# A change to a kernel

A Trainium2 kernel in raw Bass. Each change is traced through the code before it is run; then its result is given, and at the end why.

## The inputs

From the reference program:

~~~python
D_MODEL = 1024
BATCH = 1
SEQ = 256
DEPTH = 2
N_NSA_HEADS = 8
N_NSA_KV = 2
NSA_GROUP = N_NSA_HEADS // N_NSA_KV
N_SB_HEADS = 4
N_FOX_HEADS = 4
HEAD_DIM = D_MODEL // (N_NSA_HEADS + N_SB_HEADS + N_FOX_HEADS)
MIX_WIDTH = (N_NSA_HEADS + N_SB_HEADS + N_FOX_HEADS) * HEAD_DIM
ROPE_DIM = HEAD_DIM // 4
ROPE_THETA = 500000.0
CMP_BLOCK = 32
CMP_STRIDE = 16
CMP_HIDDEN = HEAD_DIM
SEL_BLOCK = 64
SEL_TOPK = 16
WINDOW = 512
Q_BLOCK = 128
SEL_Q_BLOCK = 32
MEM_LEN = 256
N_MEM_HEADS = 4
MEM_HEAD_DIM = 64
D_FF = 2816
CONV_WIDTH = 3
EPS = 1e-6
NSA_Q = N_NSA_HEADS * HEAD_DIM
NSA_KV = N_NSA_KV * HEAD_DIM
NSA_GATES = 3 * N_NSA_HEADS
SB_W = N_SB_HEADS * HEAD_DIM
FOX_W = N_FOX_HEADS * HEAD_DIM
IN_COLS = NSA_Q + 6 * NSA_KV + NSA_GATES + 3 * SB_W + 3 * FOX_W + N_FOX_HEADS
GRID_W = 64
CTX_LEN = 256
N_MIXERS = 2
RET_HEADS = 4
RET_QK_DIM = D_MODEL // RET_HEADS
RET_V_DIM = 2 * D_MODEL // RET_HEADS
RET_CHUNK = 128
DECAY_EXP_FWD = 5.0
DECAY_EXP_BWD = 5.5
def setup_inputs(seed=0):
    out = dict(first_inputs(seed))
    for name, value in second_inputs(seed + 1).items():
        if name != "x":
            out[name + "_2"] = value
    return out
def setup_inputs(seed=0):
    import zlib
    import numpy as np
    out = dict(_drawn_inputs(seed))
    spreads = {}
    factors = {'norm_mix': 3.144,
     'b_forget': 3.522,
     'cmp_pe_k': 8.0,
     'norm_cross': 8.0,
     'norm_mem': 8.0,
     'conv_b': 4.748,
     'norm_mix_2': 3.9,
     'norm_ffn_2': 6.535,
     'final_norm_2': 2.715}
    for name, (base, spread) in spreads.items():
        noise = np.random.default_rng([zlib.crc32(name.encode()), seed]).standard_normal(out[name].shape)
        drawn = base * np.exp(spread * noise) if base else spread * noise
        out[name] = __import__('jax').numpy.asarray(drawn.astype(out[name].dtype))
    for name, factor in factors.items():
        out[name] = (out[name] * factor).astype(out[name].dtype)
    return out
~~~

## The kernel

This version passes the check below. Parts that the changes do not touch are left out, as marked.

~~~python
import numpy as np
from contextlib import ExitStack
import concourse.bass as bass
from concourse import mybir
S = 256
D = 1024
KB = D // 128
DEPTH = 2
DH = 64
D_FF = 2816
FB = D_FF // 128
NC_BLK = 16
N_CMP = 15
CMP_L = 32
IN_COLS = 2844
EPS = 1e-6
NEG = -1e30
PIECE = 1024
# ... lines 19 to 46 stand in the diff
    return _v[0] - n
V_MIX = _take(2 * KB)
V_CROSS = _take(2 * KB)
V_MEM = _take(2 * KB)
V_FFN = _take(2 * KB)
V_CW = _take(DEPTH * 2 * FB * 3)
# ... lines 53 to 60 stand in the diff
V_CW2 = _take(3 * KB)
V_FINAL = _take(KB)
V_FINAL1 = _take(KB)
NV = _v[0]
_v[0] = 0
C_ID = _take(128)
C_ONES = _take(128)
# ... lines 68 to 76 left out
NCONST = _v[0]
def constants():
    c = np.zeros((128, NCONST), np.float32)
    p = np.arange(128)[:, None]
    f = np.arange(128)[None, :]
    c[:, C_ID:C_ID + 128] = p == f
    c[:, C_ONES:C_ONES + 128] = 1
    c[:, C_ROT:C_ROT + 128] = (-1.0 * ((f % 64 < 8) & (p == f + 8)) + 1.0 * ((f % 64 >= 8) & (f % 64 < 16) & (p == f - 8)))
    c[:, C_TRI:C_TRI + 128] = p <= f
    c[:, C_NTRI:C_NTRI + 128] = -1.0 * (p >= f)
    c[:, C_NONE:C_NONE + 128] = -1
    c[:, C_MQK:C_MQK + 128] = np.where(f > p, NEG, 0)
    c[:, C_MKQ:C_MKQ + 128] = np.where(p >= f, NEG, 0)
    for qt in range(2):
        n = np.arange(NC_BLK)[None, :]
        ok = (n < N_CMP) & (16 * n + CMP_L - 1 <= qt * 128 + p)
        c[:, C_CMP + qt * NC_BLK:C_CMP + (qt + 1) * NC_BLK] = np.where(ok, 0, NEG)
    for j in range(4):
        for g in range(2):
            c[:, C_BM + 2 * j + g] = (np.arange(128) // NC_BLK == g * 4 + j) & (np.arange(128) % NC_BLK < N_CMP)
    c[:, C_EPS] = EPS
    return c
def rope_first():
    inv = 500000.0 ** (-np.arange(8, dtype=np.float64) / 8)
    ang = inv[:, None] * np.arange(S)[None, :]
    cos, sin = np.ones((64, S)), np.zeros((64, S))
    cos[0:8], cos[8:16], sin[0:8], sin[8:16] = np.cos(ang), np.cos(ang), np.sin(ang), np.sin(ang)
    t = np.stack([np.concatenate([a, a]) for a in (cos, sin)], 1)
    return np.ascontiguousarray(t.astype(np.float32))
def rope_second():
    inv = 10000.0 ** (-np.arange(64, dtype=np.float64) / 64)
    t = np.arange(S)
    out = np.zeros((128, 4, S))
    for half, pos in enumerate((t // 64, t % 64)):
        ang = inv[:, None] * pos[None, :]
        out[:, half] = np.concatenate([np.cos(ang)] * 2)
        out[:, 2 + half] = np.concatenate([np.sin(ang)] * 2)
    p, f = np.arange(128)[:, None], np.arange(128)[None, :]
    rot = -1.0 * (p == f + 64) + 1.0 * (p == f - 64)
    return np.ascontiguousarray(np.concatenate([rot, out.reshape(128, -1)], 1).astype(np.float32))
def decays():
    out = np.zeros((RET_HEADS, 128, 4, S))
    i = np.arange(S)[None, :]
    j = np.arange(S)[:, None]
    for h in range(RET_HEADS):
        lf, lb = np.log1p(-2.0 ** (-5.0 - h)), np.log1p(-2.0 ** (-5.5 - h))
        own = np.where(i >= j, np.exp(np.maximum(i - j, 0) * lf), 0) + np.where(j >= i, np.exp(np.maximum(j - i, 0) * lb), 0)
        ctx = np.exp((i + 1.0 + S - 1 - j) * lf) + np.exp((S - i + j) * lb)
        out[h] = np.concatenate([own, ctx]).reshape(4, 128, S).transpose(1, 0, 2)
    return np.ascontiguousarray(out.astype(np.float32))
class Chain:
    def __init__(self, eng, sem):
        self.eng, self.sem, self.n, self.i, self.per = eng, sem, 0, None, 0
    def value(self):
        return self.n if self.i is None else self.i * self.per + self.n
    def link(self, ins):
        ins.then_inc(self.sem, 1)
        self.n += 1
        self.eng.wait_ge(self.sem, self.value())
    def enter(self, i, per):
        self.i, self.per, self.n_in = i, per, self.n
# ... lines 138 to 144 stand in the diff
    ctx = ExitStack()
    with ctx:
        def sb(name, shape, dt=F32):
            return ctx.enter_context(nc.sbuf_tensor(name, shape, dt))
        def sem(name):
            return ctx.enter_context(nc.semaphore(name))
        ring = sb("ring", [128, RING, PIECE])
# ... lines 152 to 160 left out
        vecs = sb("vecs", [128, NV])
        const = sb("const", [128, NCONST])
# ... lines 163 to 169 stand in the diff
        gates = sb("gates", [128, 2, 24])
        fu = sb("fu", [128, 2, 4])
# ... lines 172 to 174 left out
        CC = sb("CC", [128, S])
        w2bd = sb("w2bd", [128, 2, 128])
# ... lines 177 to 196 stand in the diff
        arena_at = nc.sbuf_base
        sb("arena", [128, ARENA // 4])
        def at(name, shape, kb, dt=F32):
            return nc.alloc_sbuf_tensor_at(name, shape, dt, offset=arena_at + kb * 1024)
        P = at("P", [128, 22, S], 0)
# ... lines 202 to 218 stand in the diff
        acc = [ctx.enter_context(nc.psum_tensor(f"acc{i}", [128, 512], F32)) for i in range(4)]
        proj = [ctx.enter_context(nc.psum_tensor(f"proj{i}", [128, 512], F32)) for i in range(2)]
        ob = [ctx.enter_context(nc.psum_tensor(f"ob{i}", [128, 512], F32)) for i in range(2)]
        misc = ob[1]
        ident = const[:, C_ID:C_ID + 128]
        ones = const[:, C_ONES:C_ONES + 128]
        eps = const[:, C_EPS:C_EPS + 1]
        in_x, in_mem, in_vec, in_const, in_ctx = (sem(n) for n in ("in_x", "in_mem", "in_vec", "in_const", "in_ctx"))
        in_rope1, in_rope2, in_gw, in_w1, in_w2 = (sem(n) for n in ("in_rope1", "in_rope2", "in_gw", "in_w1", "in_w2"))
        in_decay = [sem("in_decay0"), sem("in_decay1")]
        arrived = [sem(f"arrived{r}") for r in range(RING)]
        loaded = sem("loaded")
        consumed = sem("consumed")
        wh_ready = sem("wh_ready")
        mm_done = sem("mm_done")
# ... lines 234 to 238 left out
        setup_a, setup_v, setup_p = sem("setup_a"), sem("setup_v"), sem("setup_p")
        gwh_ready, gwl_ready, gate_mm, gates_ready, fa_ready, fl_ready, fw_ready, cc_mm, cc_ready = (
            sem(n) for n in ("gwh_ready", "gwl_ready", "gate_mm", "gates_ready", "fa_ready", "fl_ready", "fw_ready", "cc_mm", "cc_ready"))
        rope_mm, cos_done, rope_done = sem("rope_mm"), sem("cos_done"), sem("rope_done")
        turn_mm, turned = sem("turn_mm"), sem("turned")
        kb_ready, hid_mm, hid_ready, cmp_mm, kc_ready, vc_ready = (
            sem(n) for n in ("kb_ready", "hid_mm", "hid_ready", "cmp_mm", "kc_ready", "vc_ready"))
        cs_mm, cs_ready, ce_ready, pc_ready, pct_mm, pct_ready = (
            sem(n) for n in ("cs_mm", "cs_ready", "ce_ready", "pc_ready", "pct_mm", "pct_ready"))
        sc_ready, max_ready, exp_ready, p_ready, t_mm, pt_ready, pv_done = (
            sem(n) for n in ("sc_ready", "max_ready", "exp_ready", "p_ready", "t_mm", "pt_ready", "pv_done"))
        ln_ready, sp_ready, cut_ready = (sem(n) for n in ("ln_ready", "sp_ready", "cut_ready"))
# ... lines 251 to 258 stand in the diff
        block = ctx.enter_context(nc.Block())
        def units_first():
            out = []
            for j in range(4):
                for g in range(2):
                    for branch in (1, 2):
                        out.append(dict(kind="soft", b=j, g=g, q=P[64 * g:64 * g + 64, j, :],
                                        k=P[64 * g:64 * g + 64, 8 + branch, :], v=2 * (branch - 1),
                                        gate=(g * 4 + j) * 3 + branch, first=False))
# ... lines 268 to 277 left out
        def finish(units):
            for n, u in enumerate(units):
                u["ends"] = n + 1 == len(units) or units[n + 1]["b"] != u["b"]
                u["starts"] = n == 0 or units[n - 1]["b"] != u["b"]
# ... lines 282 to 287 stand in the diff
        VMEM = {"full": Vm}
        def loop(eng, steps, step, chain=None, per=0, peel=False):
            if peel:
# ... lines 291 to 329 left out
        def _(act):
            A = nc.scalar.activation
            chain = Chain(act, a_chain)
# ... lines 333 to 336 left out
            def weights(k, evac=None, per=0, peel=False, before=None, tail=None):
                st = TABLE[k]
                def step(i, last):
                    for s in range(2):
                        if last and s == 1 and tail:
                            tail()
                        act.wait_ge(mm_done, i * 2 + (st["p0"] + s + 1))
                        if before:
                            before(i, s)
                        if not last:
                            split(next_piece(st, i, s), s)
                        elif k + 1 < len(TABLE):
                            split(TABLE[k + 1]["r0"] + s, s)
                        if evac:
                            evac(i, s)
                loop(act, st["steps"], step, chain, per, peel)
                if evac:
                    n["q"] += st["steps"]
# ... lines 355 to 357 left out
            def copy_to(dst, scale=1.0):
                def evac(i, s):
# ... lines 360 to 372 left out
            def norm(src, shift=None, sel=0, final=False, squared=False, ahead=None, ahead_wait=None):
                m = n["norm"]
                if not squared:
                    for kb in range(KB):
                        square(src, m, kb)
                act.wait_ge(sq_used, 8 * m + 8)
                A(rms[:], misc[:, 0:S], ACT.Sqrt, bias=eps, scale=1.0 / D).then_inc(rms_ready, 1)
                n["norm"] += 1
                if final:
                    return
                m = n["split"]
                n["split"] += 1
                for kb in range(KB):
                    act.wait_ge(t_ready, 8 * m + kb + 1)
                    A(AH[:, kb, sel, :], scr2[:, kb % 4, :], ACT.Identity,
                      bias=0.0 if shift is None else shift[:, kb:kb + 1]).then_inc(nh_ready, 1)
                    if kb == 0 and ahead_wait:
                        ahead_wait()
                    if ahead is not None:
                        square(ahead, n["norm"], kb)
            def x_is(count):
                act.wait_ge(x_ready, count)
            def attend(units):
                u0, U = n["u"], len(units)
                def exps(v):
# ... lines 398 to 410 left out
                    for qt, (c, w) in enumerate(((0, 256), (256, 256)) if un["kind"] == "full" else ((0, 128), (128, 256))):
                        ins = A(scr1[:, 2 * (u % 2):2 * (u % 2) + 2, :].rearrange("p a n -> p (a n)")[:, c:c + w],
                                acc[u % 2][:, c:c + w], ACT.Exp, bias=nmax[:, u % 2, qt:qt + 1],
                                accum_out=sums[:, u % 2, qt:qt + 1])
# ... lines 415 to 440 left out
            act.wait_ge(in_const, 16)
            A(identb[:], ident, ACT.Copy)
# ... lines 443 to 449 stand in the diff
                else:
                    act.wait_ge(in_x, 16)
                    split(0, 0)
                    split(1, 1)
            for i in range(DEPTH):
                k0 = i * len(FIRST)
                if i:
                    act.wait_ge(nl_ready, 8 * n["norm"])
                    act.dma_start(memT[:], memT_d).then_inc(in_mem, 16)
                act.wait_ge(in_mem, 16 * (i + 1))
                norm(memT, sel=1, ahead=x, ahead_wait=x_there)
# ... lines 461 to 520 left out
                def up(step, s):
# ... lines 522 to 526 left out
                    cb = vecs[:, bass.ds(V_CB + i * 2 * FB + j, 1)]
# ... lines 528 to 530 left out
                    if s == 1:
                        act.wait_ge(bank_free[0], step + (n["q"] + 2))
                        A(cv[:, 0, :], cv[:, 0, :], ACT.Silu).then_inc(silu_ready, 1)
# ... lines 534 to 538 left out
                upper(FB - 1, n["pair"] + FB)
                n["pair"] += FB
                weights(k0 + 7, tail=squares(2) if i == DEPTH - 1 else None)
# ... lines 542 to 548 stand in the diff
                        A(cv[:, 0, :], proj[0][:, 0:S], ACT.Silu).then_inc(bank_free[0], 1)
# ... lines 550 to 552 left out
                act.preload_act_table(ACT.Silu)
                weights(k, swiglu)
                weights(k + 1, tail=squares(1))
# ... lines 556 to 567 stand in the diff
                A(G2[:, i * 2 + s, :], proj[s][:, 0:S], ACT.Silu).then_inc(bank_free[s], 1)
            act.preload_act_table(ACT.Silu)
            weights(K + 1, gate)
            def keys(i, s):
                A(K2[:, i * 2 + s, :], proj[s][:], ACT.Copy, scale=256 ** -0.5).then_inc(bank_free[s], 1)
            weights(K + 2, keys)
            def values(i, s):
                act.wait_ge(turn_mm, i * 2 + (4 * DEPTH + s - 1))
                A(scr1[:, 2 * s:2 * s + 2, :].rearrange("p a n -> p (a n)"), proj[s][:], ACT.Copy).then_inc(bank_free[s], 1)
            weights(K + 3, values)
            act.wait_ge(rope_done, 2 * DEPTH + 8)
            act.dma_start(D2[:, 0, :], decay_d[0]).then_inc(in_decay[0], 16)
            for h in range(RET_HEADS):
                if h + 1 < RET_HEADS:
                    if h:
                        act.wait_ge(ret_w, 2 * h)
                    act.dma_start(D2[:, (h + 1) % 2, :], decay_d[h + 1]).then_inc(in_decay[(h + 1) % 2], 16)
                o = ob if h % 2 == 0 else proj
                for b in range(2):
                    act.wait_ge(ret_o, h + 1)
                    A(scr2[:, 2 * b:2 * b + 2, :].rearrange("p a n -> p (a n)"), o[b][:], ACT.Square).then_inc(ret_sq, 1)
                act.wait_ge(ret_ms, h + 1)
                A(rms[:], acc[2][:, 0:S], ACT.Sqrt, bias=eps, scale=1.0 / 512).then_inc(ret_rms, 1)
                act.wait_ge(ret_t, h + 1)
                A(AH[:, 2 * h:2 * h + 2, :, :].rearrange("p a b n -> p (a b) n"), G2[:, 4 * h:4 * h + 4, :], ACT.Copy).then_inc(ret_h, 1)
# ... lines 593 to 599 stand in the diff
                    act.wait_ge(bank_free[1], i + (q + 1))
                    A(cv[:, 0, :], proj[0][:, 0:S], ACT.Copy).then_inc(bank_free[0], 1)
            weights(K + 7, conv_in)
            q2 = n["q"]
            act.wait_ge(bank_free[1], q2 + 1)
            def conv_gate(i, s):
                A(cv[:, s, :], CU[:, i * 2 + s, 1:S + 1], ACT.Copy,
                  scale=vecs[:, bass.ds(i * 2 + (V_CW2 + KB + s), 1)]).then_inc(tap_ready, 1)
# ... lines 608 to 616 left out
        def _(dve):
            V = nc.vector
            chain = Chain(dve, v_chain)
            n = dict(norm=0, split=0, q=0, u=0, soft=0, stick=0, o=0, tap=0, pair=0, gated=0, x=0, bank=0)
            def split(r, p, s):
                dve.wait_ge(wh_ready, p + 1)
                V.tensor_tensor(WL[:, s, :], ring[:, r % RING, :], WH[:, s, :].bitcast(F32), ALU.subtract).then_inc(consumed, 1)
# ... lines 624 to 636 stand in the diff
                    dve.wait_ge(bank_done, n["bank"])
                    if gate is None:
                        V.tensor_tensor(x[:, 2 * b:2 * b + 2, :], x[:, 2 * b:2 * b + 2, :],
                                        acc[b][:].rearrange("p (a n) -> p a n", a=2), ALU.add).then_inc(x_ready, 1)
                        n["x"] += 1
                        continue
                    for kb in (2 * b, 2 * b + 1):
                        V.scalar_tensor_tensor(out=x[:, kb, :], in0=acc[b][:, kb % 2 * S:kb % 2 * S + S], scalar=gate[:, kb:kb + 1],
# ... lines 645 to 655 stand in the diff
                    for s in range(2):
                        if last and s == 1 and into_x:
                            residual(gate)
                        if before:
                            dve.wait_ge(mm_done, i * 2 + (st["p0"] + s + 1))
                            before(i, s)
                        if not last:
                            split(next_piece(st, i, s), i * 2 + (st["p0"] + 2 + s), s)
                        elif k + 1 < len(TABLE):
                            split(TABLE[k + 1]["r0"] + s, TABLE[k + 1]["p0"] + s, s)
                        if evac:
                            if not before:
                                dve.wait_ge(mm_done, i * 2 + (st["p0"] + s + 1))
# ... lines 669 to 687 stand in the diff
                dve.wait_ge(fh_ready, count)
                V.tensor_tensor(FL[:, step, :], prod[:], FH[:, step, :].bitcast(F32), ALU.subtract).then_inc(fl2_ready, 1)
            def norm(src, gain, sel=0, shift=None, final=None):
# ... lines 691 to 718 left out
            def attend(units):
# ... lines 720 to 723 left out
                def first(v):
# ... lines 725 to 747 left out
                            ins = V.tensor_scalar(p, p, r, gates[:, qt, un["gate"]:un["gate"] + 1], ALU.mult, ALU.mult)
# ... lines 749 to 769 left out
            dve.sem_inc(bank_free[1], 1)
            dve.wait_ge(in_vec, 16)
            dve.wait_ge(in_const, 16)
            for i in range(DEPTH):
                k0 = i * len(FIRST)
# ... lines 775 to 779 left out
                    dve.wait_ge(in_x, 16)
# ... lines 781 to 791 stand in the diff
                chain.link(V.tensor_tensor(fu[:], misc[:, 0:56].rearrange("p (t c) -> p t c", t=2)[:, :, 24:28],
                                           vecs[:, V_BF + 4 * i:V_BF + 4 * i + 4].unsqueeze(1).to_broadcast([128, 2, 4]), ALU.add))
                V.scalar_tensor_tensor(out=fa[:], in0=fu[:], scalar=-1.0, in1=fu[:], op0=ALU.mult, op1=ALU.max).then_inc(fa_ready, 1)
                dve.wait_ge(fl_ready, i + 1)
                chain.link(V.scalar_tensor_tensor(out=fw[:, :, 32:36], in0=fu[:], scalar=0.0, in1=fl[:], op0=ALU.min, op1=ALU.subtract))
                V.tensor_scalar(fw[:, :, 0:4], fw[:, :, 32:36], -1.0, None, ALU.mult).then_inc(fw_ready, 1)
                for part, (b0, nb, banks) in enumerate(((0, 4, (0, 1)), (8, 3, (2, 3)))):
                    dve.wait_ge(rope_mm, 2 * i + part + 1)
                    for c, bank in enumerate(banks):
                        w = min(2, nb - 2 * c)
                        V.tensor_tensor(scr1[:, 2 * c:2 * c + w, :], acc[bank][:, 0:w * S].rearrange("p (a n) -> p a n", a=w),
                                        rope1[:, 1, :].unsqueeze(1).to_broadcast([128, w, S]), ALU.mult).then_inc(v_chain, 1)
                        chain.n += 1
                    dve.wait_ge(v_chain, chain.n)
# ... lines 806 to 811 stand in the diff
                                const[:, C_BM:C_BM + 8].rearrange("p (j g) -> p j g", g=2).unsqueeze(3).to_broadcast([128, 4, 2, 64]),
                                ALU.mult).then_inc(vc_ready, 1)
# ... lines 814 to 821 left out
                V.tensor_tensor(cs[:], cs[:], cmx[:].unsqueeze(3).to_broadcast([128, 2, 8, NC_BLK]), ALU.subtract).then_inc(cs_ready, 1)
                dve.wait_ge(ce_ready, i + 1)
                chain.link(V.tensor_reduce(cmx[:], cs[:], AX.X, ALU.add))
                chain.link(V.tensor_scalar(cmx[:], cmx[:], 1e-30, None, ALU.max))
                chain.link(V.reciprocal(cmx[:], cmx[:]))
# ... lines 827 to 833 stand in the diff
                attend(units_memory())
                weights(k0 + 5, into_x=True)
                norm(x, vecs[:, V_FFN + i * KB:V_FFN + (i + 1) * KB])
                def up(step, s):
# ... lines 838 to 842 left out
                    V.scalar_tensor_tensor(out=cv[:, s, 2:S], in0=proj[s][:, 0:S - 2], scalar=vecs[:, bass.ds(j + cw, 1)],
                                           in1=cv[:, s, 2:S], op0=ALU.mult, op1=ALU.add).then_inc(bank_free[s], 1)
                    if s == 1:
# ... lines 846 to 849 left out
                        V.tensor_tensor(prod[:], cv[:, 0, :], cv[:, 1, :], ALU.mult).then_inc(prod_ready, 1)
# ... lines 851 to 854 left out
                dve.wait_ge(prod_ready, n["pair"] + FB)
                lower(FB - 1, n["gated"] + FB)
# ... lines 857 to 879 stand in the diff
                    if s == 0:
# ... lines 881 to 883 left out
                    V.tensor_tensor(prod[:], cv[:, 0, :], proj[1][:, 0:S], ALU.mult).then_inc(bank_free[1], 1)
                def swiglu(step, s):
                    if s == 1:
# ... lines 887 to 896 stand in the diff
            n["q"] += 4 + 8 + 4
            st = TABLE[K + 3]
            def turned_out(i, s, m):
                dve.wait_ge(turn_mm, m)
                V.tensor_copy(V2[:, :, bass.ds(i * 256 + s * 128, 128)], acc[s][:].rearrange("p (a n) -> p a n", a=4)).then_inc(turned_v, 1)
# ... lines 902 to 937 left out
            for h in range(RET_HEADS):
# ... lines 939 to 945 left out
                dve.wait_ge(ret_rms, h + 1)
                chain.link(V.reciprocal(rstd[:], rms[:]))
                g4 = G2[:, 4 * h:4 * h + 4, :]
                V.tensor_tensor(g4, g4, rstd[:].unsqueeze(1).to_broadcast([128, 4, S]), ALU.mult).then_inc(ret_t, 1)
                dve.wait_ge(ret_h, h + 1)
                hi = AH[:, 2 * h:2 * h + 2, :, :].rearrange("p a b n -> p (a b) n")
# ... lines 952 to 960 stand in the diff
                    dve.wait_ge(bank_free[0], i + (q + 2))
                    V.tensor_tensor(CU[:, i, 1:S + 1], cv[:, 0, :], proj[1][:, 0:S], ALU.mult).then_inc(bank_free[1], 1)
            dve.wait_ge(setup_p, 2 + DEPTH)
            weights(K + 7, conv_in)
            dve.wait_ge(bank_free[1], n["q"] + 1)
            def conv_gate(i, s):
# ... lines 967 to 971 left out
                V.tensor_tensor(prod[:], cv[:, s, :], proj[s][:, 0:S], ALU.mult).then_inc(bank_free[s], 1)
            def conv_lower(i, s):
                dve.wait_ge(fh_ready, i * 2 + (n["gated"] + s + 1))
                V.tensor_tensor(FL[:, i * 2 + s, :], prod[:], FH[:, i * 2 + s, :].bitcast(F32), ALU.subtract).then_inc(fl2_ready, 1)
# ... lines 976 to 982 stand in the diff
        def _(pool):
            G = nc.gpsimd
            G.memset(w2bd[:], 0.0).then_inc(p_chain, 1)
            pool.wait_ge(p_chain, 1)
            pool.sem_inc(setup_p, 1)
            links = 1
# ... lines 989 to 999 stand in the diff
                    pe0 = V_PE + (2 * i + which) * CMP_L
                    G.memset(out[:, :, N_CMP:NC_BLK], 0.0).then_inc(p_chain, 1)
                    for half in range(2):
                        G.tensor_tensor(out[:, 16 * half:16 * half + 16, 0:N_CMP], rows[:, :, half:half + N_CMP],
                                        vecs[:, pe0 + 16 * half:pe0 + 16 * half + 16].unsqueeze(2).to_broadcast([128, 16, N_CMP]),
                                        ALU.add).then_inc(p_chain, 1)
                    pool.wait_ge(p_chain, links + 3)
                    pool.sem_inc(kb_ready, 1)
# ... lines 1008 to 1018 left out
                for v, un in enumerate(units_first()):
                    if un["kind"] == "stick":
# ... lines 1021 to 1024 left out
                        G.affine_select(out=d, in_=d, pattern=[[0, 2], [1, 128]], compare_op=ALU.is_gt, fill=0.0,
                                        base=0, channel_multiplier=-1).then_inc(cut_ready, 1)
# ... lines 1027 to 1041 left out
        def _(pe):
            T = nc.tensor
            n = dict(norm=0, split=0, q=0, u=0, soft=0, o=0, bank=0)
            def mm(out, lhsT, rhs, start, stop):
                return T.matmul(out, lhsT, rhs, start=start, stop=stop, skip_group_check=True)
# ... lines 1047 to 1050 left out
            def norm(split=True):
                m = n["norm"]
                n["split"] += split
                for kb in range(KB):
                    pe.wait_ge(sq_ready, 8 * m + kb + 1)
                    mm(misc[:, 0:S], ones, scr1[:, kb % 4, :], kb == 0, kb == KB - 1).then_inc(sq_used, 1)
                n["norm"] += 1
            def make(k, hi, lo, w=S, fresh=False):
# ... lines 1059 to 1072 left out
                def first_step():
# ... lines 1074 to 1083 left out
                    for s in range(2):
                        pe.wait_ge(consumed, piece_place(st, 0, s) + 1)
# ... lines 1086 to 1092 stand in the diff
                    step(0)
                if st["steps"] > alone:
# ... lines 1095 to 1097 left out
            def add(k, hi, lo, after_first=None):
# ... lines 1099 to 1225 left out
            for i in range(DEPTH):
                k0 = i * len(FIRST)
# ... lines 1228 to 1307 left out
                pe.wait_ge(ol_ready, n["o"])
                add(k0 + 5, lambda s0, s: AH[:, s0 * 2 + s, 0, :], lambda s0, s: AL[:, s0 * 2 + s, 0, :])
# ... lines 1310 to 1322 stand in the diff
                make(k, X(AH), X(AL), fresh=True)
                add_gated(k + 1, gated - FB, FB)
# ... lines 1325 to 1424 left out
    kb, nb = w.shape[0] // 128, w.shape[1] // 128
# ... lines 1426 to 1432 left out
def layout(inp):
# ... lines 1434 to 1440 left out
    pieces = {}
    for i in range(DEPTH):
# ... lines 1443 to 1448 left out
        pieces["mq", i] = outputs_first(a["w_mq"][i])
        pieces["mo", i] = inputs_first(a["w_mo"][i])
# ... lines 1451 to 1457 stand in the diff
    pieces["rq", 0], pieces["rk", 0], pieces["rv", 0], pieces["rg", 0] = r[0:8], r[8:16], r[16:32], r[32:48]
    pieces["ro", 0] = inputs_first(a["ret_w_o_2"][0])
    c = outputs_first(a["conv_w_in_2"][0])
    pieces["cx", 1] = np.stack([c[8:16], c[16:24]], 1).reshape(16, 128, PIECE)
# ... lines 1462 to 1483 stand in the diff
    v[:, V_BF:V_BF + 8] = a["b_forget"].reshape(1, -1)
    for i in range(DEPTH):
        for which, name in ((0, "cmp_pe_k"), (1, "cmp_pe_v")):
            at = V_PE + (2 * i + which) * CMP_L
# ... lines 1488 to 1491 left out
    gw = np.stack([np.concatenate([a["w_in"][i][:, 1280:1304], a["w_in"][i][:, f0:]], 1).reshape(KB, 128, 28).transpose(1, 0, 2)
                   for i in range(DEPTH)])
# ... lines 1494 to 1500 stand in the diff
    from concourse.bass_utils import run_bass_kernel_spmd
    arrays = layout(inputs)
# ... lines 1503 to 1509 left out
~~~

## The check

Each version is built for the chip and then run in the instruction-level simulator with its race detector on. The run must end, and the outputs must be finite and agree with the reference within bounds. A version can fail by a data race, a semaphore race, a deadlock, NaN or inf, wrong values, a read of memory that it has not written, or a refusal by the build. The simulator fills memory that was never written with NaN and refuses most reads of bytes that still belong to an earlier tile. The race detector takes semaphore waits and drains, with what follows from them, as order. Queue order serves between TensorE's matmuls and transposes, except in the row-tile case below; on another engine it does not order a compute instruction's write after an earlier compute instruction's read, whatever the distance. It also counts as data races, when nothing orders them, two engines on one PSUM bank and 32-partition quadrant, reads included; two matmuls from different row tiles of one tiling mode into one bank and quadrant; and two Pool instructions in which different Q7 cores both read or both write the same 16 partitions, the cores being counted from each operand's start partition. A wait on an engine's compute instruction covers its earlier compute instructions. Most reads of SBUF or PSUM bytes last written under another tensor's name are refused, padding included.

## Change 1, to the kernel above

~~~diff
--- before.py
+++ after.py
@@ -19,28 +19,34 @@
 RING = 8
 LAG = 5
 RET_HEADS = 4
-FIRST = [("q", 8, 2), ("kv", 14, 2), ("mkv", 4, 0), ("out", 8, 1), ("mq", 2, 0), ("mo", 2, 0),
-         ("up", 2 * FB, 0), ("down", FB, 2)]
-STAGES = [(name, i, n, ada) for i in range(DEPTH) for name, n, ada in FIRST]
-STAGES += [("rq", 0, 8, 0), ("rg", 0, 16, 0), ("rk", 0, 8, 0), ("rv", 0, 16, 0), ("ro", 0, 16, 0),
-           ("f13", 0, 2 * FB, 0), ("f2", 0, FB, 0),
-           ("cx", 1, 16, 0), ("cb", 1, 8, 0), ("co", 1, 8, 0), ("f13", 1, 2 * FB, 0), ("f2", 1, FB, 0)]
+FIRST = ["q", "kv", "mkv", "out", "mq", "mo", "up", "down"]
+STAGES = [("q", 0, 8, 0, 0), ("kv", 0, 14, 0, 0), ("mkv", 0, 4, 0, 0), ("out", 0, 8, 0, 16), ("mq", 0, 2, 0, 0), ("mo", 0, 2, 0, 0),
+          ("up", 0, 2 * FB, 0, 0), ("down", 0, FB, 2, 0),
+          ("q", 1, 8, 0, 0), ("kv", 1, 14, 0, 0), ("mkv", 1, 4, 0, 0), ("out", 1, 8, 0, 10), ("mq", 1, 2, 0, 0), ("mo", 1, 2, 0, 0),
+          ("up", 1, 2 * FB, 0, 0), ("down", 1, FB, 0, 0),
+          ("rq", 0, 8, 2, 0), ("rg", 0, 16, 2, 0), ("rk", 0, 8, 2, 0), ("rv", 0, 16, 0, 0), ("ro", 0, 16, 2, 0),
+          ("f13", 0, 2 * FB, 0, 0), ("f2", 0, FB, 0, 0),
+          ("cx", 1, 16, 0, 0), ("cb", 1, 8, 0, 0), ("co", 1, 8, 0, 0), ("f13", 1, 2 * FB, 0, 0), ("f2", 1, FB, 0, 0)]
+N_MOD = 48
 def stage_table():
-    table, r, p = [], 0, 0
-    for name, i, n, ada in STAGES:
-        table.append(dict(name=name, layer=i, n=n, ada=ada, steps=n // 2, r0=r, p0=p, per=2 + ada))
-        r += n // 2 * (2 + ada)
+    table, r, p, j = [], 0, 0, 0
+    for name, i, n, ada, pre in STAGES:
+        table.append(dict(name=name, layer=i, n=n, ada=ada, pre=pre, steps=n // 2, r0=r, base=r + 2 + pre, p0=p, per=2 + ada,
+                          j_pre=j, j_step=j + pre))
+        r += n // 2 * (2 + ada) + pre
+        j += n // 2 * ada + pre
         p += n
+    assert j == DEPTH * N_MOD
     return table, r
 TABLE, N_STREAM = stage_table()
 def next_piece(st, i, s):
-    return i * st["per"] + (st["r0"] + 2 + s * (st["per"] // 2))
+    return i * st["per"] + (st["base"] + s * (st["per"] // 2))
 def piece_place(st, i, s):
     if type(i) is int and i == 0:
         return st["r0"] + s
-    return i * st["per"] + (st["r0"] + 2 - st["per"] + s * (st["per"] // 2))
+    return i * st["per"] + (st["base"] - st["per"] + s * (st["per"] // 2))
 def ada_place(st, i, a, last):
-    return i * st["per"] + (st["r0"] + 2 + (a if last else (a + 2 - st["ada"]) * (st["per"] // 2) + 1))
+    return i * st["per"] + (st["base"] + (a if last else (a + 2 - st["ada"]) * (st["per"] // 2) + 1))
 _v = [0]
 def _take(n):
     _v[0] += n
@@ -53,8 +59,6 @@
 V_CB = _take(DEPTH * 2 * FB)
 V_BF = _take(DEPTH * 4)
 V_PE = _take(DEPTH * 2 * CMP_L)
-V_C = _take(KB)
-V_CC = _take(KB)
 V_ADAB = _take(2 * 48)
 V_MIX2 = _take(2 * KB)
 V_FFN2 = _take(2 * KB)
@@ -138,7 +142,7 @@
     def leave(self, steps):
         assert self.n - self.n_in == self.per, (self.n - self.n_in, self.per)
         self.i, self.n = None, self.n_in + self.per * steps
-def transformer(nc, xT_d, memT_d, ctxT_d, stream_d, vecs_d, const_d, rope1_d, rope2_d, decay_d,
+def transformer(nc, xT_d, memT_d, ctxT_d, cond_d, stream_d, vecs_d, const_d, rope1_d, rope2_d, decay_d,
                 gw_d, w1_d, w2_d, out_d):
     F32, F32R, BF16 = mybir.dt.float32, mybir.dt.float32r, mybir.dt.bfloat16
     ALU, ACT, AX = mybir.AluOpType, mybir.ActivationFunctionType, mybir.AxisListType
@@ -163,7 +167,6 @@
         identb = sb("identb", [128, 128], BF16)
         mqkb = sb("mqkb", [128, 128], BF16)
         mkqb = sb("mkqb", [128, 128], BF16)
-        rope1 = sb("rope1", [128, 2, S])
         gw = sb("gw", [128, KB, 28])
         gwh = sb("gwh", [128, KB, 28], F32R)
         gwl = sb("gwl", [128, KB, 28], F32R)
@@ -177,20 +180,16 @@
         hidk = sb("hidk", [128, NC_BLK])
         hidv = sb("hidv", [128, 8, NC_BLK])
         kcmp = sb("kcmp", [128, NC_BLK])
-        VCb = sb("VCb", [128, 4, 128])
         cs = sb("cs", [128, 2, 8, NC_BLK])
         cmx = sb("cmx", [128, 2, 8])
-        mq = sb("mq", [128, 2, S])
-        mk = sb("mk", [128, 2, S])
-        Vm = sb("Vm", [128, 4, 128])
         nmax = sb("nmax", [128, 2, 2])
         sums = sb("sums", [128, 2, 2])
         rinv = sb("rinv", [128, 2, 2])
         cv = sb("cv", [128, 2, S])
         prod = sb("prod", [128, S])
         PcT = prod
-        csilu = sb("csilu", [128, 2 * KB])
-        mod = sb("mod", [128, DEPTH, 48])
+        crow = sb("crow", [128, PIECE])
+        mod = sb("mod", [128, DEPTH * 48])
         modc = sb("modc", [128, 2 * KB])
         gs = sb("gs", [128, 5, KB])
         ARENA = 80 * 1024
@@ -202,17 +201,22 @@
         memT = at("memT", [128, KB, S], 0)
         Vt = at("Vt", [128, 12, 128], 22)
         W1 = at("W1", [128, CMP_L, 128], 28)
+        rope1 = at("rope1", [128, 2, S], 56)
+        VCb = at("VCb", [128, 4, 128], 58)
+        mq = at("mq", [128, 2, S], 60)
+        mk = at("mk", [128, 2, S], 62)
+        Vm = at("Vm", [128, 4, 128], 64)
+        cprod = at("cprod", [128, PIECE], 68)
+        crow_ctx = at("crow_ctx", [128, PIECE], 76)
         FH = at("FH", [128, FB, S], 0, F32R)
         FL = at("FL", [128, FB, S], 22, F32R)
-        ada = at("ada", [128, 6, PIECE], 48)
-        adac = at("adac", [128, 2, PIECE], 72)
         Q2 = at("Q2", [128, 8, S], 0)
         G2 = at("G2", [128, 16, S], 8)
         K2 = at("K2", [128, 8, 2 * S], 24)
         V2 = at("V2", [128, 4, 2048], 40)
         D2 = at("D2", [128, 2, 4 * S], 72)
         rope2 = at("rope2", [128, 128 + 4 * S], 72)
-        ctxT = at("ctxT", [128, KB, S], 40)
+        ctxT = at("ctxT", [128, KB, S], 48)
         CU = at("CU", [128, KB, S + 2], 48)
         ybuf = at("ybuf", [128, KB, S], 48)
         og = ybuf
@@ -251,8 +255,8 @@
         oh_ready, ol_ready = sem("oh_ready"), sem("ol_ready")
         tap_ready, silu_ready, prod_ready, fh_ready, fl2_ready = (
             sem(n) for n in ("tap_ready", "silu_ready", "prod_ready", "fh_ready", "fl2_ready"))
-        ada_ready, mod_mm, mod_ready, ret_sc, ret_w, ret_o, ret_sq, ret_ms, ret_rms, ret_t, ret_h, ret_l = (
-            sem(n) for n in ("ada_ready", "mod_mm", "mod_ready", "ret_sc", "ret_w", "ret_o", "ret_sq", "ret_ms", "ret_rms", "ret_t", "ret_h", "ret_l"))
+        in_cond, mod_ready, ret_sc, ret_w, ret_o, ret_sq, ret_ms, ret_rms, ret_t, ret_h, ret_l = (
+            sem(n) for n in ("in_cond", "mod_ready", "ret_sc", "ret_w", "ret_o", "ret_sq", "ret_ms", "ret_rms", "ret_t", "ret_h", "ret_l"))
         y_ready, out_done, turned_v = sem("y_ready"), sem("out_done"), sem("turned_v")
         half_mm, in_w1_half = sem("half_mm"), sem("in_w1_half")
         bank_done = sem("bank_done")
@@ -282,6 +286,8 @@
             return units
         def count(units, kinds):
             return sum(u["kind"] in kinds for u in units)
+        def mod_of(layer, c):
+            return mod[:, 48 * layer + KB * c:48 * layer + KB * c + KB]
         def is_first(step):
             return type(step) is int and step == 0
         SOFT = ("soft", "fox", "full")
@@ -443,7 +449,12 @@
             A(mqkb[:], const[:, C_MQK:C_MQK + 128], ACT.Copy)
             A(mkqb[:], const[:, C_MKQ:C_MKQ + 128], ACT.Copy)
             act.wait_ge(in_vec, 16)
-            A(csilu[:], vecs[:, V_C:V_C + 2 * KB], ACT.Silu).then_inc(setup_a, 1)
+            act.dma_start(crow[:], cond_d[0:1, :].to_broadcast([128, PIECE])).then_inc(in_cond, 16)
+            act.dma_start(crow_ctx[:], cond_d[1:2, :].to_broadcast([128, PIECE])).then_inc(in_cond, 16)
+            act.dma_start(ctxT[:], ctxT_d).then_inc(in_ctx, 16)
+            act.wait_ge(in_cond, 32)
+            A(crow[:], crow[:], ACT.Silu).then_inc(setup_a, 1)
+            A(crow_ctx[:], crow_ctx[:], ACT.Silu).then_inc(setup_a, 1)
             def x_there():
                 if n["x"]:
                     x_is(n["x"])
@@ -542,7 +553,7 @@
                 n["x"] += 4
             K = DEPTH * len(FIRST)
             def second_ffn(k, layer, first):
-                norm(x, shift=mod[:, layer, 24:32], squared=True)
+                norm(x, shift=mod_of(layer, 3), squared=True)
                 q = n["q"] + 1
                 def swiglu(step, s):
                     if s == 0:
@@ -556,12 +567,12 @@
                 n["x"] += 8
             norm(x, squared=True, final=True)
             n["x"] += 8
-            act.wait_ge(mod_ready, 2)
-            act.dma_start(ctxT[:], ctxT_d).then_inc(in_ctx, 16)
+            act.wait_ge(mm_done, TABLE[K]["p0"])
             act.dma_start(rope2[:], rope2_d).then_inc(in_rope2, 16)
             x_is(n["x"])
             act.wait_ge(in_ctx, 16)
-            norm(x, shift=mod[:, 0, 0:8], ahead=ctxT)
+            act.wait_ge(mod_ready, 1)
+            norm(x, shift=mod_of(0, 0), ahead=ctxT)
             norm(ctxT, shift=modc[:, 0:8], sel=1, squared=True)
             weights(K, copy_to(lambda j: Q2[:, j, :]))
             def gate(i, s):
@@ -593,7 +604,8 @@
             weights(K + 4, tail=squares(1))
             n["x"] += 8
             second_ffn(K + 5, 0, True)
-            norm(x, shift=mod[:, 1, 0:8], squared=True)
+            act.wait_ge(mod_ready, 2)
+            norm(x, shift=mod_of(1, 0), squared=True)
             q = n["q"]
             def conv_in(i, s):
                 if s == 0:
@@ -624,13 +636,16 @@
             def ada_piece(r, j, ctx_too, last):
                 dve.wait_ge(loaded, r + 1)
                 dve.wait_ge(consumed, r if last else r - 1)
-                g, kb = j // KB, j % KB
-                ins = V.scalar_tensor_tensor(out=ada[:, g, :], in0=ring[:, r % RING, :], scalar=csilu[:, bass.ds(kb, 1)],
-                                             in1=ada[:, g, :], op0=ALU.mult, op1=ALU.add)
+                piece = ring[:, r % RING, :]
                 if ctx_too:
-                    ins = V.scalar_tensor_tensor(out=adac[:, g, :], in0=ring[:, r % RING, :], scalar=csilu[:, bass.ds(kb + KB, 1)],
-                                                 in1=adac[:, g, :], op0=ALU.mult, op1=ALU.add)
-                ins.then_inc(consumed, 1)
+                    chain.link(V.scalar_tensor_tensor(out=cprod[:], in0=piece, scalar=1.0, in1=crow_ctx[:],
+                                                      op0=ALU.mult, op1=ALU.mult, accum_out=modc[:, j:j + 1]))
+                V.scalar_tensor_tensor(out=piece, in0=piece, scalar=1.0, in1=crow[:],
+                                       op0=ALU.mult, op1=ALU.mult, accum_out=mod[:, bass.ds(j, 1)]).then_inc(consumed, 1)
+            def ada_ahead(k):
+                st = TABLE[k]
+                for a in range(st["pre"]):
+                    ada_piece(st["r0"] + 2 + a, st["j_pre"] + a, st["j_pre"] + a < 16, True)
             def residual(gate):
                 for b in range(4):
                     n["bank"] += 1
@@ -645,11 +660,11 @@
                                                in1=x[:, kb, :], op0=ALU.mult, op1=ALU.add).then_inc(x_ready, 1)
                     n["x"] += 2
                 dve.wait_ge(x_ready, n["x"])
-            def weights(k, evac=None, per=0, j0=0, ctx_to=0, peel=False, before=None, gate=None, into_x=False):
+            def weights(k, evac=None, per=0, peel=False, before=None, gate=None, into_x=False):
                 st = TABLE[k]
-                def part(i, last, both):
+                def part(i, last):
                     def ada(a):
-                        ada_piece(ada_place(st, i, a, last), i * st["ada"] + (j0 + a), both, last)
+                        ada_piece(ada_place(st, i, a, last), i * st["ada"] + (st["j_step"] + a), False, last)
                     if last:
                         for a in range(st["ada"]):
                             ada(a)
@@ -669,19 +684,18 @@
                             evac(i, s)
                         if not last and s >= 2 - st["ada"]:
                             ada(s - (2 - st["ada"]))
-                both = min(max(ctx_to - j0, 0) // max(st["ada"], 1), st["steps"] - 1)
                 if peel:
-                    part(0, False, both > 0)
-                for a, b, flag in ((1 if peel else 0, both, True), (max(both, 1 if peel else 0), st["steps"] - 1, False)):
-                    if b > a:
-                        with dve.Fori(a, b) as i:
-                            chain.enter(i, per)
-                            chain.n -= a * per
-                            chain.n_in -= a * per
-                            part(i, False, flag)
-                        chain.i = None
-                        chain.n = chain.n_in + per * b
-                part(st["steps"] - 1, True, j0 + st["steps"] * st["ada"] <= ctx_to)
+                    part(0, False)
+                first = 1 if peel else 0
+                if st["steps"] - 1 > first:
+                    with dve.Fori(first, st["steps"] - 1) as i:
+                        chain.enter(i, per)
+                        chain.n -= first * per
+                        chain.n_in -= first * per
+                        part(i, False)
+                    chain.i = None
+                    chain.n = chain.n_in + per * (st["steps"] - 1)
+                part(st["steps"] - 1, True)
                 if evac:
                     n["q"] += st["steps"]
             def lower(step, count):
@@ -781,11 +795,8 @@
                 norm(x, vecs[:, V_MIX + i * KB:V_MIX + (i + 1) * KB])
                 dve.wait_ge(gwh_ready, i + 1)
                 V.tensor_tensor(gwl[:], gw[:], gwh[:].bitcast(F32), ALU.subtract).then_inc(gwl_ready, 1)
-                dve.wait_ge(ada_ready, 2 * (i + 1))
-                dve.wait_ge(setup_a, 1)
-                both = 16 if i == 0 else 0
-                weights(k0, j0=0, ctx_to=both)
-                weights(k0 + 1, j0=8, ctx_to=both)
+                weights(k0)
+                weights(k0 + 1)
                 weights(k0 + 2)
                 n["q"] += 4 + 7 + 2
                 dve.wait_ge(gates_ready, i + 1)
@@ -806,6 +817,8 @@
                     dve.wait_ge(cos_done, 2 * i + part + 1)
                     V.tensor_tensor(P[:, b0:b0 + nb, :], P[:, b0:b0 + nb, :], scr1[:, 0:nb, :], ALU.add).then_inc(rope_done, 1)
                     dve.wait_ge(rope_done, 2 * i + part + 1)
+                dve.wait_ge(setup_a, 2)
+                ada_ahead(k0 + 3)
                 dve.wait_ge(cmp_mm, 2 * i + 1)
                 V.tensor_tensor(VCb[:].rearrange("p j (g e) -> p j g e", g=2),
                                 ob[0][:, 0:128].rearrange("p (g e) -> p g e", g=2).unsqueeze(1).to_broadcast([128, 4, 2, 64]),
@@ -827,7 +840,7 @@
                 chain.link(V.tensor_tensor(cmx[:], cmx[:], gates[:].rearrange("p t (h b) -> p t h b", b=3)[:, :, :, 0], ALU.mult))
                 V.tensor_tensor(cs[:], cs[:], cmx[:].unsqueeze(3).to_broadcast([128, 2, 8, NC_BLK]), ALU.mult).then_inc(pc_ready, 1)
                 attend(units_first())
-                weights(k0 + 3, j0=22, into_x=True)
+                weights(k0 + 3, into_x=True)
                 norm(x, vecs[:, V_CROSS + i * KB:V_CROSS + (i + 1) * KB])
                 weights(k0 + 4)
                 n["q"] += 1
@@ -857,23 +870,25 @@
                 n["tap"] += 2 * FB
                 n["pair"] += FB
                 n["gated"] += FB
-                weights(k0 + 7, j0=26, into_x=True)
-                dve.wait_ge(mod_mm, i + 1)
-                ins = V.tensor_tensor(mod[:, i, :], ob[0][:, 0:48], vecs[:, V_ADAB + 48 * i:V_ADAB + 48 * (i + 1)], ALU.add)
-                if i == 0:
-                    ins = V.tensor_tensor(modc[:], ob[0][:, 48:64], vecs[:, V_ADAB:V_ADAB + 16], ALU.add)
-                chain.link(ins)
-                dve.sem_inc(mod_ready, 1)
+                weights(k0 + 7, into_x=True)
             K = DEPTH * len(FIRST)
             norm(x, vecs[:, V_FINAL1:V_FINAL1 + KB], final=(x, x_ready))
             n["x"] += KB
             dve.wait_ge(x_ready, n["x"])
-            for c, (scale, gain) in enumerate(((mod[:, 0, 8:16], V_MIX2), (modc[:, 8:16], V_MIX2), (mod[:, 0, 32:40], V_FFN2),
-                                               (mod[:, 1, 8:16], V_MIX2 + KB), (mod[:, 1, 32:40], V_FFN2 + KB))):
-                chain.link(V.scalar_tensor_tensor(out=gs[:, c, :], in0=scale, scalar=1.0, in1=vecs[:, gain:gain + KB],
-                                                  op0=ALU.add, op1=ALU.mult))
+            chain.link(V.tensor_tensor(modc[:], modc[:], vecs[:, V_ADAB:V_ADAB + 16], ALU.add))
+            def modulations(layer):
+                whole = mod[:, 48 * layer:48 * layer + 48]
+                chain.link(V.tensor_tensor(whole, whole, vecs[:, V_ADAB + 48 * layer:V_ADAB + 48 * layer + 48], ALU.add))
+                dve.sem_inc(mod_ready, 1)
+                scales = [(2 * layer, mod_of(layer, 1), V_MIX2 + KB * layer), (2 * layer + 1, mod_of(layer, 4), V_FFN2 + KB * layer)]
+                if layer == 0:
+                    scales.append((4, modc[:, 8:16], V_MIX2))
+                for c, scale, gain in scales:
+                    chain.link(V.scalar_tensor_tensor(out=gs[:, c, :], in0=scale, scalar=1.0, in1=vecs[:, gain:gain + KB],
+                                                      op0=ALU.add, op1=ALU.mult))
+            modulations(0)
             def second_ffn(k, layer):
-                norm(x, gs[:, 2 + 2 * layer, :], shift=mod[:, layer, 24:32])
+                norm(x, gs[:, 1 + 2 * layer, :], shift=mod_of(layer, 3))
                 q = n["q"] + 1
                 gated = n["gated"]
                 def product(step, s):
@@ -887,10 +902,10 @@
                         lower(step, step + (gated + 1))
                 weights(k, swiglu, before=product)
                 n["gated"] += FB
-                weights(k + 1, gate=mod[:, layer, 40:48], into_x=True)
-            norm(x, gs[:, 0, :], shift=mod[:, 0, 0:8])
+                weights(k + 1, gate=mod_of(layer, 5), into_x=True)
+            norm(x, gs[:, 0, :], shift=mod_of(0, 0))
             dve.wait_ge(in_ctx, 16)
-            norm(ctxT, gs[:, 1, :], sel=1, shift=modc[:, 0:8])
+            norm(ctxT, gs[:, 4, :], sel=1, shift=modc[:, 0:8])
             weights(K)
             weights(K + 1)
             weights(K + 2)
@@ -952,9 +967,10 @@
                 V.tensor_tensor(AL[:, 2 * h:2 * h + 2, :, :].rearrange("p a b n -> p (a b) n"), g4, hi.bitcast(F32),
                                 ALU.subtract).then_inc(ret_l, 1)
             dve.wait_ge(ret_l, RET_HEADS)
-            weights(K + 4, gate=mod[:, 0, 16:24], into_x=True)
+            weights(K + 4, gate=mod_of(0, 2), into_x=True)
             second_ffn(K + 5, 0)
-            norm(x, gs[:, 3, :], shift=mod[:, 1, 0:8])
+            modulations(1)
+            norm(x, gs[:, 2, :], shift=mod_of(1, 0))
             q = n["q"]
             def conv_in(i, s):
                 if s == 1:
@@ -976,7 +992,7 @@
                 dve.wait_ge(fl2_ready, i * 2 + (n["gated"] + s + 1))
             weights(K + 8, conv_lower, per=4, before=conv_gate)
             n["gated"] += 8
-            weights(K + 9, gate=mod[:, 1, 16:24], into_x=True)
+            weights(K + 9, gate=mod_of(1, 2), into_x=True)
             second_ffn(K + 10, 1)
             norm(x, vecs[:, V_FINAL:V_FINAL + KB], final=(ybuf, y_ready))
         @block.gpsimd
@@ -989,11 +1005,8 @@
             stick = 0
             for i in range(DEPTH):
                 if i:
-                    pool.wait_ge(mod_ready, i)
                     pool.wait_ge(mm_done, TABLE[i * len(FIRST)]["p0"])
                 G.memset(W1[:], 0.0).then_inc(setup_p, 1)
-                G.memset(ada[:], 0.0).then_inc(ada_ready, 1)
-                G.memset(adac[:], 0.0).then_inc(ada_ready, 1)
                 def compressed_rows(links, which, blk, dst):
                     rows = P[:, blk, :].rearrange("p (n r) -> p r n", r=16)
                     out = dst.rearrange("p a n -> p (a n)").rearrange("p (l n) -> p l n", n=NC_BLK)
@@ -1086,7 +1099,7 @@
                         for kb in range(KB):
                             ins = mm(proj[s][:, 0:w], lower(s, kb), hi(kb), False, kb == KB - 1)
                         ins.then_inc(mm_done, 1)
-                alone = 1 if st["ada"] or fresh else 0
+                alone = 1 if st["ada"] or st["pre"] or fresh else 0
                 if fresh:
                     first_step()
                 elif alone:
@@ -1310,13 +1323,6 @@
                 norm()
                 make(k0 + 6, X(AH), X(AL), fresh=True)
                 add_gated(k0 + 7, FB * i, FB)
-                pe.wait_ge(consumed, TABLE[k0 + 8]["r0"])
-                for b in range(48):
-                    ins = mm(ob[0][:, b:b + 1], ada[:, b // 8, 128 * (b % 8):128 * (b % 8) + 128], ones[:, 0:1], True, True)
-                if i == 0:
-                    for b in range(16):
-                        ins = mm(ob[0][:, 48 + b:49 + b], adac[:, b // 8, 128 * (b % 8):128 * (b % 8) + 128], ones[:, 0:1], True, True)
-                ins.then_inc(mod_mm, 1)
             K = DEPTH * len(FIRST)
             def second_ffn(k, gated):
                 norm()
@@ -1451,7 +1457,7 @@
         up = outputs_first(a["w_up"][i])
         pieces["up", i] = np.stack([up[:FB], up[FB:]], 1).reshape(2 * FB, 128, PIECE)
         pieces["down", i] = inputs_first(a["w_down"][i])
-        pieces["ada", i] = a["ada_w_2"][i].reshape(KB, 128, 6, PIECE).transpose(2, 0, 1, 3).reshape(48, 128, PIECE)
+        pieces["ada", i] = a["ada_w_2"][i].T.reshape(N_MOD, 128, PIECE)
         pieces["f13", i] = np.stack([outputs_first(a["ffn_w1_2"][i]), outputs_first(a["ffn_w3_2"][i])], 1).reshape(2 * FB, 128, PIECE)
         pieces["f2", i] = inputs_first(a["ffn_w2_2"][i])
     r = outputs_first(a["ret_w_qkvg_2"][0])
@@ -1462,22 +1468,22 @@
     pieces["cb", 1] = c[0:8]
     pieces["co", 1] = inputs_first(a["conv_w_out_2"][0])
     stream = np.empty((N_STREAM, 128, PIECE), np.float32)
-    ada_at = [0, 0]
-    for at, (name, i, n, ada) in enumerate(STAGES):
+    ada = np.concatenate([pieces["ada", i] for i in range(DEPTH)])
+    for at, (name, i, n, per_step, pre) in enumerate(STAGES):
         assert len(pieces[name, i]) == n, (name, len(pieces[name, i]), n)
         st, w = TABLE[at], pieces[name, i]
         stream[st["r0"]], stream[st["r0"] + 1] = w[0], w[1]
+        for k in range(pre):
+            stream[st["r0"] + 2 + k] = ada[st["j_pre"] + k]
         for step in range(st["steps"]):
             last = step == st["steps"] - 1
             for half in range(0 if last else 2):
                 stream[next_piece(st, step, half)] = w[2 * step + 2 + half]
-            for k in range(ada):
-                stream[ada_place(st, step, k, last)] = pieces["ada", i][ada_at[i]]
-                ada_at[i] += 1
-    assert ada_at == [48, 48]
+            for k in range(per_step):
+                stream[ada_place(st, step, k, last)] = ada[st["j_step"] + step * per_step + k]
     v = np.empty((128, NV), np.float32)
     for at, name in ((V_MIX, "norm_mix"), (V_CROSS, "norm_cross"), (V_MEM, "norm_mem"), (V_FFN, "norm_ffn"),
-                     (V_CW, "conv_w"), (V_CB, "conv_b"), (V_C, "c_2"), (V_CC, "c_ctx_2"), (V_ADAB, "ada_b_2"),
+                     (V_CW, "conv_w"), (V_CB, "conv_b"), (V_ADAB, "ada_b_2"),
                      (V_MIX2, "norm_mix_2"), (V_FFN2, "norm_ffn_2"), (V_CW2, "conv_w_2")):
         t = columns(a[name].reshape(-1))
         v[:, at:at + t.shape[1]] = t
@@ -1494,7 +1500,7 @@
     w1 = np.stack([np.stack([a[n_][i].transpose(1, 0, 2) for n_ in ("cmp_wk1", "cmp_wv1")]) for i in range(DEPTH)])
     w2 = np.stack([np.stack([a[n_][i] for n_ in ("cmp_wk2", "cmp_wv2")]) for i in range(DEPTH)])
     return dict(xT=features_first(a["x"][0]), memT=features_first(a["mem"][0]), ctxT=features_first(a["ctx_2"][0]),
-                stream=stream, vecs=v, const=constants(), rope1=rope_first(), rope2=rope_second(), decay=decays().reshape(RET_HEADS, 128, 4 * S),
+                cond=np.ascontiguousarray(np.stack([a["c_2"][0], a["c_ctx_2"]])), stream=stream, vecs=v, const=constants(), rope1=rope_first(), rope2=rope_second(), decay=decays().reshape(RET_HEADS, 128, 4 * S),
                 gw=np.ascontiguousarray(gw), w1=np.ascontiguousarray(w1), w2=np.ascontiguousarray(w2))
 def kernel(**inputs):
     import concourse.bacc as bacc
~~~

### Trace

1. Inventory, in diff order.
- Tables: `STAGES` gains `pre`; `base`, `j_pre` and `j_step` are added; the piece formulas use `base`.
- `V_C` and `V_CC` go. `cond_d` arrives.
- SBUF: `rope1`, `VCb`, `mq`, `mk`, `Vm` move into the arena; `cprod`, `crow_ctx`, `crow` are new; `ada`, `adac`, `csilu` go; `ctxT` moves to 48; `mod` becomes flat.
- Semaphores: `ada_ready` and `mod_mm` go, `in_cond` comes.
- ACT: condition and context loads, two Silus, `mod_ready` waits.
- DVE: `ada_piece` with `accum_out`, `ada_ahead`, `modulations`.
- Pool: two memsets and one wait removed. PE: `alone` changed, modulation matmuls removed.
- Host: stream layout and `cond`.

2. Do the modulation columns add up to 96? Running `j`: out0 gives 16, down0 gives 11*2, so 38; out1 gives 10, so 48. Then rq 8 (56), rg 16 (72), rk 8 (80), ro 16 (96). The assertion holds. Layer 0 is complete at 48, before stage K; layer 1 is complete at ro, before `modulations(1)`.

3. Do the stream places tile without gaps? For out0, `per` is 2 and `pre` 16: pieces r0, r0+1, then r0+2..r0+17 modulation, base r0+18. `next_piece(0,s)` is r0+18+s; `piece_place(1,s)` is 18-2+2+s, the same. For rq, `per` 4, base r0+2: step 0 gives weights at base+0 and base+2, modulation at base+1 and base+3; step 2 weights are base+8 and base+10. Last step 3 gives modulation at base+12 and base+13. Length is 2+12+2=16=4*4. Host and device share these functions.

4. On DVE, does consumption follow piece order? `weights(k0+2)` ends by splitting r0 and r0+1 of out. `ada_ahead` then waits `loaded` r+1 and `consumed` r for r=r0+2 onward. Each ends with `.then_inc(consumed, 1)`; the sixteenth leaves r0+18, which is where the splits in `weights(k0+3)` begin. The loader needs only `consumed` progress, which DVE itself supplies, so no cycle appears in the printed lines.

5. `alone` in `make` includes `pre`, because a symbolic i=0 in `piece_place` would give r0+16+s for out0. The out stage's PE call and the body of `add` are left out, so its peeling of step 0 cannot be read. The old out had `ada` 1, for which symbolic i=0 also gave a wrong place (r0-1), so step 0 was handled apart in the passing code; whether by a condition on `ada` is not printed.

6. The modulation instruction now writes the ring in place. Could a DMA or the context product collide? For j<16, the product into `cprod` goes through `chain.link`, whose wait finishes its reading of `piece` before the overwrite. The second instruction increments `consumed` on completion, and the loader's reuse of a slot rests on that count. ACT never splits modulation pieces. Both inputs are full 128-partition SBUF tensors starting in one quadrant, so the Vector engine's hang rule in the Trainium skill, on inputs in different quadrants, does not arise.

7. Values: old column b was output 128*b+p, summed over the contraction on PE. New `mod[p,j]` is the free-dimension sum of `ada_w_2.T` row 128*j+p times silu(c). The indices match `mod_of`. `accum_out` on this instruction is taken as the additive sum its name and use require; the skill notes describe the accumulator read as a second instruction, still on DVE.

8. Arena bytes in KiB: P 0–22, Vt 22–28, W1 28–44, ctxT 48–56, rope1 56–58, VCb 58–60, mq 60–62, mk 62–64, Vm 64–66, cprod 68–72, crow_ctx 76–80. FH and FL stop at 44. So `rope1` survives to layer 1 and early `ctxT` survives to K. Then `rope2` covers 72–76.5, overlapping `crow_ctx`. Is that a race? The last `crow_ctx` read is chain-linked in layer 0, ahead of out's `consumed` increments, on which PE waits before `mm_done`; ACT waits `mm_done` at `TABLE[K]["p0"]`. Closed by that line.

9. V2 (40–72) overlays the end of W1 and FL, ctxT, rope1, VCb, mq, mk, Vm and cprod. Its writes wait on `turn_mm` in K+3, after PE finished the memory attention and after the K norms consumed ctxT. Outside the arena, 10 KiB of tensors leave and a 4 KiB `crow` arrives, so space shrinks.

10. ACT setup: `in_cond` receives 16+16 and is awaited at 32, the full total, so the two-DMA shared-semaphore hazard is avoided. Silus raise `setup_a` to 2, DVE waits 2. An unseen wait at 1 on the bf16 constants would still be covered, since those copies precede the first Silu on ACT.

11. Pool lost `mod_ready`. `W1` at layer 1 overwrites FL of layer 0; its readers are the down matmuls, covered by `mm_done` at `p0` of stage 8. DVE's FL writes precede those matmuls through `fl2_ready`. The memsets that used `ada_ready` go with their only printed waiter.

12. Do the `mod` reads have producers done? `modulations(0)` follows a chain-waited norm, later on DVE than piece 47. Its bias add is linked before `mod_ready` 1; `modc` was linked just before. ACT waits 1 before `mod_of(0, 0)` and 2 before `mod_of(1, 0)`. `gs` slots: 0,1,4 for layer 0, 2,3 for layer 1; the uses 0, 4, 1, 2, 3 agree. Layer 1 accumulations during K touch columns 48–95 while ACT reads 0–47.

13. PE's removed `consumed` wait guarded only the `ada` matmuls, and their `ob[0]` output has no reader left. Host: `cond` follows `ctxT` in both the dict and the signature, and all remaining `vecs` columns shown are still filled.

14. Forecast: no printed line leads to a fault. The riskiest new access is the in-place ring write, closed by `chain.link` and the attached `consumed` increment; the residual doubt is the unseen `add` for out. A pass is expected.

Verdict before the run: it passes the check (chance of passing: 77 in 100).

### Result

The version passed the check.

## Why change 1 passed

A near version read memory that it had not written, or went out of bounds:

~~~text
RuntimeError: Attempt to read data for sbuf tensor modc (id: 43) accessed memory that's partially uninitialized
~~~

From that version to this one:

~~~diff
--- before.py
+++ after.py
@@ -21,7 +21,7 @@
 RET_HEADS = 4
 FIRST = ["q", "kv", "mkv", "out", "mq", "mo", "up", "down"]
-STAGES = [("q", 0, 8, 0, 0), ("kv", 0, 14, 0, 0), ("mkv", 0, 4, 0, 0), ("out", 0, 8, 0, 14), ("mq", 0, 2, 0, 0), ("mo", 0, 2, 0, 0),
+STAGES = [("q", 0, 8, 0, 0), ("kv", 0, 14, 0, 0), ("mkv", 0, 4, 0, 0), ("out", 0, 8, 0, 16), ("mq", 0, 2, 0, 0), ("mo", 0, 2, 0, 0),
           ("up", 0, 2 * FB, 0, 0), ("down", 0, FB, 2, 0),
-          ("q", 1, 8, 0, 0), ("kv", 1, 14, 0, 0), ("mkv", 1, 4, 0, 0), ("out", 1, 8, 0, 12), ("mq", 1, 2, 0, 0), ("mo", 1, 2, 0, 0),
+          ("q", 1, 8, 0, 0), ("kv", 1, 14, 0, 0), ("mkv", 1, 4, 0, 0), ("out", 1, 8, 0, 10), ("mq", 1, 2, 0, 0), ("mo", 1, 2, 0, 0),
           ("up", 1, 2 * FB, 0, 0), ("down", 1, FB, 0, 0),
           ("rq", 0, 8, 2, 0), ("rg", 0, 16, 2, 0), ("rk", 0, 8, 2, 0), ("rv", 0, 16, 0, 0), ("ro", 0, 16, 2, 0),
~~~

The rule comes from the code and the near version's message: all 16 columns of `modc` must be written before `modc[:]` is read. The only printed writer before that read is the context branch of `ada_piece`, `accum_out=modc[:, j:j + 1]`, taken when `ctx_too` is true.

`ada_ahead` passes `st["j_pre"] + a < 16`, while the pieces inside `weights` pass a literal `False`: `ada_piece(ada_place(st, i, a, last), i * st["ada"] + (st["j_step"] + a), False, last)`. So pieces 0 to 15 must all lie in the `pre` run of the first out stage. `("out", 0, 8, 0, 16)` puts them there, and `modc` is complete before `V.tensor_tensor(modc[:], modc[:], ...)`.

The near version gave that stage 14 and the second out stage 12. The total is still 14+22+12+48 = 96, so `assert j == DEPTH * N_MOD` accepts it. Pieces 14 and 15 then fall in the first down stage, where `False` skips the context product. Columns 14 and 15 are never written, and the full read is refused as "partially uninitialized" on `modc`. The message does not name the reading instruction; the bias add is the likely one, as the first printed read.

The other large risk, the in-place write of the ring piece, is kept right by `chain.link` on the context product before it and by the `consumed` increment on the overwriting instruction itself.

The trace in hindsight. The forecast was right. One detail of step 7 is loose: in the old code DVE summed the eight `kb` blocks of the contraction into `ada`, and PE summed only over the 128 partitions; the column index it gives is right. No other step is contradicted by the printed code. The nearest it came to the deciding point was step 2, which counted "out0 gives 16", and step 6, which spoke of "For j<16"; neither joined the two to say that `modc` has 16 columns and that `weights` passes `False` for the context product. Step 12 noted that the `modc` add was linked but not that every column had a writer. Recounted: 16+22+10+48 = 96, and the arena ranges in step 8 hold.

Step 5 rested on the left-out body of `add`, step 4 on the left-out loader, and step 7 on an assumed additive `accum_out`; the pass settles these for the simulator. On a chip they are not run.

To carry over. When a change fills an accumulator from only one of two call sites under an index test, check that this site's index range covers every column later read; a total-count assertion does not show it.
